# A change to a kernel

A Trainium2 kernel in raw Bass. Each change is traced through the code before it is run; then its result is given, and at the end why.

## The inputs

From the reference program:

~~~python
D_MODEL = 1024
BATCH = 1
SEQ = 256
DEPTH = 4
N_MIXERS = 3
HEAD_DIM = 64
N_HEADS = D_MODEL // HEAD_DIM
MIX_WIDTH = N_HEADS * HEAD_DIM
ROT_DIM = HEAD_DIM // 4
ROPE_THETA = 500000.0
Q_BLOCK = 128
IDX_HEADS = 8
IDX_DIM = 64
IDX_ROT = IDX_DIM // 4
TOPK_MAX = 256
DSA_BLOCK = 32
FOX_HEADS = N_HEADS
MLA_HEADS = N_HEADS
MLA_NOPE = 64
MLA_ROPE = 32
MLA_V = 64
Q_LORA = 384
KV_LORA = 256
D_FF = 2816
ALPHA = (2.0 * DEPTH) ** 0.25
BETA = (8.0 * DEPTH) ** -0.25
LN_EPS = 1e-5
RMS_EPS = 1e-6
N_DSA = (DEPTH + 2) // 3
N_FOX = (DEPTH + 1) // 3
N_MLA = DEPTH // 3
DSA_IN = 3 * MIX_WIDTH + IDX_HEADS * IDX_DIM + IDX_DIM + IDX_HEADS
FOX_IN = 3 * MIX_WIDTH + FOX_HEADS
MLA_IN = Q_LORA + KV_LORA + MLA_ROPE
DEPTH_2 = 1
ATTN_SCALE = HEAD_DIM ** -0.5
SWA_HEADS = 8
SWA_KV_HEADS = 2
SWA_WINDOW = 128
SWA_Q = SWA_HEADS * HEAD_DIM
SWA_KV = SWA_KV_HEADS * HEAD_DIM
SSM_WIDTH = 512
SSM_GROUP = 16
SSM_GROUPS = SSM_WIDTH // SSM_GROUP
SSM_STATE = 64
DT_MIN = 0.001
def setup_inputs(seed=0):
    out = dict(first_inputs(seed))
    for name, value in second_inputs(seed + 1).items():
        if name != "x":
            out[name + "_2"] = value
    return out
def setup_inputs(seed=0):
    import zlib
    import numpy as np
    out = dict(_drawn_inputs(seed))
    spreads = {}
    factors = {'mla_q_norm_g': 8.0,
     'mla_kv_norm_g': 8.0,
     'norm_mix_2': 5.933,
     'sinks_2': 44.072,
     'lam_re_2': 64.0,
     'lam_im_2': 37.856,
     'log_step_2': 39.736,
     'b_re_2': 54.056,
     'b_im_2': 53.712,
     'c_re_2': 54.224,
     'c_im_2': 53.064,
     'norm_ffn_2': 8.699,
     'norm_final_2': 7.992}
    for name, (base, spread) in spreads.items():
        noise = np.random.default_rng([zlib.crc32(name.encode()), seed]).standard_normal(out[name].shape)
        drawn = base * np.exp(spread * noise) if base else spread * noise
        out[name] = __import__('jax').numpy.asarray(drawn.astype(out[name].dtype))
    for name, factor in factors.items():
        out[name] = (out[name] * factor).astype(out[name].dtype)
    return out
~~~

## The kernel

This version passes the check below. Parts that the changes do not touch are left out, as marked.

~~~python
from contextlib import ExitStack
import numpy as np
import concourse.bass as bass
from concourse import mybir
F32 = mybir.dt.float32
F32R = mybir.dt.float32r
ALU = mybir.AluOpType
ACT = mybir.ActivationFunctionType
AX_X = mybir.AxisListType.X
P = 128
S = 256
NT = S // P
DM = 1024
KT = DM // P
# ... lines 15 to 22 left out
SLOTS = 5
# ... lines 24 to 62 left out
NORMED = dict(var_ready=2, rstd_ready=2, nmr_ready=2, xn_act=2, xn_dve=2)
TURNED = dict(t_done=4, xt_dve=4, xt_act=4, xh_ready=4, xl_ready=4, cx_ready=4)
MADE = {
    "init": TURNED,
    "norm": NORMED | TURNED,
    "final": NORMED,
    "ffn": dict(h0_done=FIT, silu_done=2 * FIT, g_made=2 * FIT, gt_done=FIT, gh_ready=FIT, gl_ready=FIT, y0_done=1, y_half=2),
# ... lines 70 to 83 left out
def stages_plan():
    plan = [dict(kind="init", c=2 * ALPHA)]
    for layer in range(DEPTH):
        mix = ("dsa", "fox", "mla", "dsa")[layer]
        plan.append(dict(kind="ffn", w=0, layer=layer, units=3 * FIT))
        plan.append(dict(kind="norm", g=3 * layer, eps=4 * LN_EPS, c=ALPHA))
# ... lines 90 to 97 left out
        plan.append(dict(kind="attn", mix=mix, layer=layer, j=layer // 3, units=units))
        plan.append(dict(kind="oproj", layer=layer, units=4))
        plan.append(dict(kind="norm", g=3 * layer + 1, eps=LN_EPS, c=2 * ALPHA))
        plan.append(dict(kind="ffn", w=1, layer=layer, units=3 * FIT))
        if layer < DEPTH - 1:
            plan.append(dict(kind="norm", g=3 * layer + 2, eps=4 * LN_EPS, c=2 * ALPHA))
    plan += [
        dict(kind="norm", g=12, eps=RMS_EPS, rms=True, lift=4 * LN_EPS),
        dict(kind="attn", mix="col", units=6),
        dict(kind="ssm_in", units=2),
        dict(kind="ssm", units=15),
        dict(kind="glu", units=2),
        dict(kind="branches", units=3),
        dict(kind="oproj2", units=4),
        dict(kind="norm", g=13, eps=RMS_EPS, rms=True),
        dict(kind="ff", units=2 * FK),
        dict(kind="final", eps=RMS_EPS, rms=True),
    ]
    unit, base = 0, {name: n for names in CREDITS.values() for name, n in names.items()}
    for n, st in enumerate(plan):
        st.setdefault("units", 0)
        st["u"] = unit
        st["base"] = dict(base)
        st["prev"] = plan[n - 1] if n else None
        st["next"] = plan[n + 1] if n + 1 < len(plan) else None
        unit += st["units"]
# ... lines 124 to 129 stand in the diff
            mla, col = st["mix"] == "mla", st["mix"] == "col"
            fills = (2 if mla else 1.5) * NH // 2
            made.update(x_filled0=int(fills), x_filled1=int(fills), x_moved0=int(fills), x_moved1=int(fills))
            made.update(qk_moved=3 * NG if mla else 8, v_moved=2 if col else 2 * NG if mla else NG)
            if st["mix"] in ("dsa", "mla"):
                made["rope_done"] = NG
        for k, n in made.items():
# ... lines 137 to 139 left out
def ring(plan, parts):
    start = {st["kind"]: st["u"] for st in plan}
    sines = next(st["u"] for st in plan if st["kind"] == "ffn" and st["layer"] == DEPTH - 1 and st["w"] == 1)
    free, held, turns = list(range(SLOTS)), {}, {}
    slot, before, nth, ahead = [], [], [], []
# ... lines 145 to 161 left out
    back = next(u for u in range(start["oproj2"], len(parts)) if slot[u] == MIXED)
# ... lines 163 to 168 left out
def filler_begin(n):
    return next(i for i in range(-1, 16) if filler_chunks(i) > 4 * n)
# ... lines 171 to 175 left out
        self.eng, self.sem, self.n = eng, sem, 0
# ... lines 177 to 184 left out
def build(nc, a, out, plan, n_units):
    T = tables()
    with ExitStack() as ctx:
# ... lines 188 to 190 left out
        def sem(name):
            if name not in sems:
                sems[name] = ctx.enter_context(nc.semaphore(name))
            return sems[name]
# ... lines 195 to 202 left out
        xT = sb("xT", [P, KT, S])
        xh = sb("xh", [P, KT, S], F32R)
        xl = sb("xl", [P, KT, S], F32R)
# ... lines 206 to 225 left out
        bias = sb("bias", [P, 3 * P])
# ... lines 227 to 235 left out
        gains = sb("gains", [P, P])
        shifts = sb("shifts", [P, P])
# ... lines 238 to 258 left out
        kr = sb("kr", [P, NT, RP])
        zf = gt[:, 0, 0:3 * NT * NH].rearrange("p (n t h) -> p n t h", n=3, t=NT)
        m8z = gt[:, 1, 0:3 * NT * NH].rearrange("p (n t h) -> p n t h", n=3, t=NT)
        ps = ctx.enter_context(nc.psum_tensor("ps", [P, 8, 512], F32))
        y = ps[:, 0:4, :].rearrange("p (t n) c -> p t n c", t=NT)
# ... lines 264 to 272 stand in the diff
            bank = ((5, 6), (7, 4))[t][k // 3]
            return ps[:, bank, (k % 3) * P:(k % 3 + 1) * P]
        def by_half(t):
            return qk_tm[:, 0:1024].rearrange("p (m t c) -> p t m c", m=2, t=NT)[:, t]
        def s_flat(t):
# ... lines 278 to 301 left out
        def qk_slot(st, i, k=0):
# ... lines 303 to 326 left out
        def cosT(j):
            o = (xn[:, :, :].rearrange("p t c -> p (t c)") if j < 8 else xT[:, :, :].rearrange("p k s -> p (k s)"))
# ... lines 329 to 357 left out
        def split_lo(dve, v):
            for u in range(split_to["lo"], min(v + 1, n_units)):
                w = widths[u]
                dve.wait_ge(sem("hi_ready"), u + 1)
                dve.tensor_tensor(lo(u)[:, 0:w], raw[:, (slot[u] + 1) % SLOTS, 0:w], hi(u)[:, 0:w].bitcast(F32),
                                  ALU.subtract).then_inc(sem("lo_ready"), 1)
            split_to["lo"] = max(split_to["lo"], v + 1)
        def split_lo_half(dve, u, h):
            assert split_to["lo"] == u
            w = widths[u] // 2
            c = slice(h * w, (h + 1) * w)
            dve.wait_ge(sem("hi_ready"), u + 1)
            last = dve.tensor_tensor(lo(u)[:, c], raw[:, (slot[u] + 1) % SLOTS, c], hi(u)[:, c].bitcast(F32), ALU.subtract)
# ... lines 371 to 376 left out
        def sources(st):
            kind, L = st["kind"], st.get("layer")
            out_ = []
            if kind == "ffn":
# ... lines 381 to 452 left out
        slot, before, nth, ahead, sines_u, mixed_u, held_u = ring(plan, [0 if u == 0 else src.shape[2] if len(src.shape) == 4 else 1
                                                                       for u, src in enumerate(units)])
# ... lines 455 to 476 left out
            return pe.matmul(o, al, bh, start=False, stop=stop, skip_group_check=True)
        def feature_major(pe, o, u, c0, kts, width, h=None, l=None, ks=None):
            h, l = (xh, xl) if h is None else (h, l)
            for k in (range(kts) if ks is None else ks):
# ... lines 481 to 489 stand in the diff
                low()
                for i, k in enumerate(ks):
                    c = i * width + c0
                    last = pe.matmul(o, xl[:, k0 + k, t * P:(t + 1) * P], hi(u)[:, c:c + n], start=False,
                                     stop=final and i == len(ks) - 1, skip_group_check=True)
                return last
            for i, k in enumerate(ks):
                if only is not None and i != only:
                    continue
                c = i * width + c0
                last = mm3(pe, o, xh[:, k0 + k, t * P:(t + 1) * P], xl[:, k0 + k, t * P:(t + 1) * P],
                           hi(u)[:, c:c + n], lo(u)[:, c:c + n], first and i == 0, final and i == len(ks) - 1)
            return last
        def down(pe, u, src, k0, t, c, ns=range(2)):
            for n in ns:
                c0 = c * DM + n * 512
                last = mm3(pe, y[:, t, n, :], src[0][:, k0 + c, t * P:(t + 1) * P], src[1][:, k0 + c, t * P:(t + 1) * P],
                           hi(u)[:, c0:c0 + 512], lo(u)[:, c0:c0 + 512], False, False)
# ... lines 508 to 513 left out
        def residual(pe, cx_ready, t, ks=range(KT)):
            pe.wait_ge(sem("cx_ready"), cx_ready + 2 * t - 2)
            for k in ks:
# ... lines 517 to 525 left out
        def _(sp):
# ... lines 527 to 530 left out
            first = raw[:, (slot[0] + 1) % SLOTS, :].rearrange("p (k h c) -> p k h c", k=4, h=2)
            for k in range(4):
                sp.dma_start(first[:, k], units[0][:, k]).then_inc(sem(f"first{k}"), 16)
# ... lines 534 to 565 left out
            for t in range(NT):
                for n in range(2):
                    c = slice(512 * n, 512 * n + 512)
# ... lines 569 to 572 left out
        def _(pool):
            def rope(buf, off, half, table, A, H, n):
# ... lines 575 to 584 left out
                pool.tensor_tensor(x1, tmp[0], tmp[1], ALU.subtract)
# ... lines 586 to 592 left out
            for st in plan:
# ... lines 594 to 601 left out
                if kind == "ffn" and u == 0:
                    pool.wait_ge(sem("consts"), N_CONSTS)
                if kind in ("norm", "final", "init") and "lift" not in st:
                    for t in range(NT):
                        if kind != "init":
                            pool.wait_ge(sem("var_ready"), b("var_ready", 0) + t + 1)
# ... lines 608 to 614 stand in the diff
                    n = st["j"]
                    pool.wait_ge(sem("ix_moved"), 2 * n + 2)
                    pool.wait_ge(sem("ix_kw"), n + 1)
                    rope(qk_tm[:, 0:1024].rearrange("p (a h d) -> p a h d", a=4, h=4), 0, 8, rope_p, 4, 4, ropes)
                    kid = qk_tm[:, 1024:1280].rearrange("p (t h d) -> p t h d", t=NT, h=2)
# ... lines 620 to 622 left out
                if kind == "ffn" and st["u"] == sines_u:
# ... lines 624 to 641 left out
                if kind == "ssm":
                    pc = Chain(pool, sem("ssm_pool"))
                    for n in range(15):
# ... lines 645 to 653 left out
                        pool.tensor_tensor(h[:, 0, :], pa[:, 0, :], pb[:, 1, :], ALU.subtract)
# ... lines 655 to 665 left out
                if kind == "attn":
# ... lines 667 to 674 left out
                    def scale(g):
# ... lines 676 to 680 left out
                    for i in range(NP):
                        scale(2 * i)
                        scale(2 * i + 1)
# ... lines 684 to 692 left out
        def _(act):
# ... lines 694 to 696 left out
            act.activation(esk[:, 0, :], mhalf[:, :], ACT.Identity)
            def steps(part):
# ... lines 699 to 704 left out
                if part == 2:
# ... lines 706 to 709 left out
                    act.activation(prm[:, CO, :], prm[:, T0, :], ACT.Sin, scale=-1.0, bias=halfpi[:, :]).then_inc(sem("prm_act"), 1)
            for st in plan:
                kind, B, u, prev = st["kind"], st["base"], st["u"], st["prev"]
                b = B.get
                def normal(t):
                    act.wait_ge(sem("nmr_ready"), b("nmr_ready", 0) + t + 1)
                    act.activation(xn[:, t, 0:512], y[:, t, 0, :], ACT.Identity, bias=nmr[:, t:t + 1],
                                   scale=rstd[:, t, 0:1]).then_inc(sem("xn_act"), 1)
                def turned(t):
                    tok = slice(t * P, (t + 1) * P)
                    for h in range(2):
                        m = 2 * t + h
                        if kind == "init" and m == 1:
                            for n in range(4):
                                act.wait_ge(sem(f"first{n}"), 16)
                                act.activation(hi(0)[:, 512 * n:512 * n + 512], raw[:, (slot[0] + 1) % SLOTS, 512 * n:512 * n + 512],
# ... lines 726 to 731 stand in the diff
                                last = act.activation(xT[:, k, tok], tb(st, t, k), ACT.Copy)
                            else:
                                last = act.activation(xT[:, k, tok], tb(st, t, k), ACT.Identity,
                                                      bias=0.0 if "rms" in st else shifts[:, g:g + 1], scale=gains[:, g:g + 1])
                        last.then_inc(sem("xt_act"), 1)
                        act.wait_ge(sem("xt_dve"), b("xt_dve", 0) + m + 1)
                        act.wait_ge(sem("xt_act"), b("xt_act", 0) + m + 1)
                        act.activation(xh[:, 4 * h:4 * h + 4, tok], xT[:, 4 * h:4 * h + 4, tok], ACT.Copy).then_inc(sem("xh_ready"), 1)
                if kind == "init":
# ... lines 741 to 743 left out
                    for h in range(2):
                        c = slice(1024 * h, 1024 * h + 1024)
# ... lines 746 to 748 left out
                if "lift" in st:
                    split_hi(act, u + 1)
                    for t in range(NT):
                        act.wait_ge(sem("lift_made"), 2 * t + 2)
                        act.activation(xT[:, :, t * P:(t + 1) * P], xn[:, t, :].rearrange("p (k s) -> p k s", k=KT), ACT.Square,
                                       accum_out=sm[:, t, 0:1]).then_inc(sem("lift_sum"), 1)
                        act.wait_ge(sem("rstd_ready"), b("rstd_ready") + 2 * t + 2)
                        act.activation(lifted(t, 0), xn[:, t, 0:512], ACT.Identity, scale=rstd[:, t, 1:2]).then_inc(sem("xn_act"), 1)
                        turned(t)
                        split_hi(act, u + 2)
                elif kind == "norm":
# ... lines 760 to 765 left out
                    if st["next"]["kind"] in ("latent", "index", "forget"):
# ... lines 767 to 771 left out
                if kind == "ffn":
# ... lines 773 to 800 left out
                if kind == "index":
# ... lines 802 to 812 left out
                    for h in range(8):
# ... lines 814 to 818 left out
                        act.activation(pr[:, h % 2, :], ps[:, 3 + h % 4, 0:3 * P], ACT.Relu, scale=0.125).then_inc(sem("ix_relu"), 1)
                if kind == "forget":
# ... lines 821 to 828 left out
                    act.activation(m8z[:, 1], m8z[:, 0], ACT.Exp, scale=-1.0).then_inc(sem("fg_a"), 1)
                    act.wait_ge(sem("fg_a"), 2)
                    act.activation(m8z[:, 2], m8z[:, 1], ACT.Ln, bias=1.0).then_inc(sem("fg_l"), 1)
                if kind == "latent":
                    split_hi(act, u + ahead[u])
                    for t in range(NT):
                        tok = slice(t * P, (t + 1) * P)
# ... lines 836 to 838 left out
                        act.activation(xn[:, t, QL:QL + KVL], ps[:, 2 * t + 1, 0:KVL], ACT.Identity, scale=rstd[:, t, 1:2]).then_inc(sem("la_cn"), 1)
                        act.wait_ge(sem("la_t"), 2 * t + 2)
                        for k in (3, 4):
                            last = act.activation(xT[:, k, tok], latent_bank(t, k), ACT.Identity, scale=gains[:, 112 + k:113 + k])
                        last.then_inc(sem("la_c"), 1)
                        act.wait_ge(sem("la_c"), 2 * t + 2)
                        act.activation(xh[:, 0:5, tok], xT[:, 0:5, tok], ACT.Copy).then_inc(sem("la_ch"), 1)
                        if t == 0:
                            split_hi(act, u + 1 + ahead[u])
                if kind == "attn":
# ... lines 849 to 873 left out
                    def exps(g):
# ... lines 875 to 878 left out
                        act.activation(pr[:, h, 0:P], s_sb[:, h, 0:P], ACT.Exp, bias=nb[:, h, 0:1],
                                       scale=sc, accum_out=sm[:, h, 0:1])
                        act.activation(pr[:, h, P:], s_sb[:, h, P:], ACT.Exp, bias=nb[:, h, 1:2],
                                       scale=sc, accum_out=sm[:, h, 1:2]).then_inc(sem("exp_done"), 1)
# ... lines 883 to 895 left out
                    else:
                        split_hi(act, u + 3 if col else unit_of(st, 1, 0))
                        if col:
                            act.wait_ge(sem("angles"), 1)
                            act.wait_ge(sem("xl_ready"), b("xl_ready"))
# ... lines 901 to 903 left out
                            act.activation(o, o, ACT.Sin, scale=-1.0, bias=halfpi[:, :]).then_inc(sem("trig"), 1)
# ... lines 905 to 909 left out
                        if col:
                            act.wait_ge(sem("trig"), 3)
                            act.activation(o, o, ACT.Sin, scale=-1.0, bias=halfpi[:, :]).then_inc(sem("trig"), 1)
# ... lines 913 to 1036 left out
                if kind == "branches":
# ... lines 1038 to 1040 left out
                    for m in range(4):
                        act.wait_ge(sem("mixed"), m + 1)
                        act.activation(xh[:, 2 * m:2 * m + 2, :], block_of(mixed, m).rearrange("p (k s) -> p k s", k=2), ACT.Copy).then_inc(sem("mix_hi"), 1)
                if kind == "ff":
# ... lines 1045 to 1053 left out
                    def high(k0):
# ... lines 1055 to 1058 left out
                        else:
                            act.wait_ge(sem("sq_done"), k0 + 1)
                            src = xT[:, 2 * j:2 * j + 2, :]
# ... lines 1062 to 1076 left out
        def _(dve):
# ... lines 1078 to 1082 left out
            def steps(part):
# ... lines 1084 to 1086 left out
                if part == 1:
                    dve.wait_ge(sem("g_t"), 1)
                    dve.tensor_copy(gains[:, 0:121], ps[:, 7, 0:121])
                    dve.tensor_copy(shifts[:, :], ps[:, 7, 128:256])
# ... lines 1091 to 1095 left out
                if part == 2:
# ... lines 1097 to 1109 left out
                    tt(R_(PHL), R_(PHR), R_(PHH), ALU.subtract).then_inc(sem("prm_ready"), 1)
                if part == 3:
# ... lines 1112 to 1121 left out
                    for out_, x1, x2_, op in ((FR, (NR, LR), (NI, LI), ALU.add), (FI, (NI, LR), (NR, LI), ALU.subtract)):
# ... lines 1123 to 1128 left out
                    for n, (g1, g2, op) in enumerate(((fr, fi, ALU.subtract), (fi, fr, ALU.add))):
# ... lines 1130 to 1132 left out
            def diagonal(c0, r, half):
                v = flat[half * 64:half * 64 + 64, c0:c0 + 1152].rearrange("p (j c) -> p j c", j=4)
                o = 1024 - c0 if c0 else 0
# ... lines 1136 to 1143 left out
            for st in plan:
# ... lines 1145 to 1158 left out
                    dve.tensor_scalar(ve[:, t, 0:1], mv[:, t, 1:2], st["eps"], None, ALU.add).then_inc(sem("var_ready"), 1)
                def normal(t):
                    dve.wait_ge(sem("rstd_ready"), b("rstd_ready", 0) + t + 1)
                    dve.scalar_tensor_tensor(out=nmr[:, t:t + 1], in0=mv[:, t, 0:1], scalar=0.0 if "rms" in st else -1.0,
                                             in1=rstd[:, t, 0:1], op0=ALU.mult, op1=ALU.mult).then_inc(sem("nmr_ready"), 1)
# ... lines 1164 to 1173 stand in the diff
                                last = dve.tensor_copy(xT[:, k, tok], tb(st, t, k))
                            else:
# ... lines 1176 to 1189 stand in the diff
                            c = slice(512 * n, 512 * n + 512)
                            dve.wait_ge(sem("hi_ready" if n == 3 else "first_hi"), 1 if n == 3 else n + 1)
                            dve.tensor_tensor(lo(0)[:, c], raw[:, (slot[0] + 1) % SLOTS, c], hi(0)[:, c].bitcast(F32),
                                              ALU.subtract).then_inc(sem("lo_ready" if n == 3 else "first_lo"), 1)
                        split_to["lo"] = 1
                    turned(0, first_low)
                    turned(1)
                    for h in range(2):
                        c = slice(1024 * h, 1024 * h + 1024)
                        dve.wait_ge(sem("hi_ready" if h else "first_hi"), 2 if h else 4)
                        dve.tensor_tensor(lo(1)[:, c], raw[:, (slot[1] + 1) % SLOTS, c], hi(1)[:, c].bitcast(F32),
                                          ALU.subtract).then_inc(sem("lo_ready" if h else "first_lo"), 1)
                    split_to["lo"] = 2
                    split_lo(dve, ahead[0] - 1)
                if "lift" in st:
                    def centred(t):
                        for n in range(2):
                            ch.link(dve.scalar_tensor_tensor(out=xn[:, t, 512 * n:512 * n + 512], in0=y[:, t, n, :], scalar=mv[:, t, 0:1],
                                                             in1=lift_gain[:, 512 * n:512 * n + 512], op0=ALU.subtract, op1=ALU.mult))
# ... lines 1209 to 1215 left out
                    def made(t):
# ... lines 1217 to 1225 left out
                    def scaled(t):
                        dve.wait_ge(sem("rstd_ready"), b("rstd_ready") + 2 * t + 2)
                        dve.wait_ge(sem("lift_made"), 2 * t + 2)
                        dve.tensor_scalar(lifted(t, 1), xn[:, t, 512:], rstd[:, t, 1:2], None, ALU.mult).then_inc(sem("xn_dve"), 1)
# ... lines 1230 to 1234 left out
                    made(0)
# ... lines 1236 to 1242 left out
                    made(1)
# ... lines 1244 to 1248 left out
                elif kind == "norm":
                    def between():
                        if prev["kind"] == "oproj" or prev["kind"] == "ffn" and ahead[u] == 3:
# ... lines 1252 to 1256 left out
                    if prev["kind"] == "oproj" or prev["kind"] == "ffn" and ahead[u] == 3:
# ... lines 1258 to 1262 left out
                    if st["next"]["kind"] in ("latent", "index", "forget"):
# ... lines 1264 to 1267 left out
                if kind == "final":
                    dve.wait_ge(sem("gain_in"), 16)
                    for t in range(NT):
# ... lines 1271 to 1280 left out
                        for n in range(2):
                            c = slice(512 * n, 512 * n + 512)
                            dve.scalar_tensor_tensor(out=xn[:, t, c], in0=y[:, t, n, :], scalar=rstd[:, t, 0:1], in1=qk_tm[:, c],
                                                     op0=ALU.mult, op1=ALU.mult).then_inc(sem("out_ready"), 1)
                if kind == "ffn":
                    A, D = ffn_units(u)
                    for i in range(FIT):
# ... lines 1288 to 1304 left out
                        dve.tensor_tensor(ol[:, c:c + 2, :], ps[:, 6, :].rearrange("p (c s) -> p c s", c=2),
                                          oh[:, c:c + 2, :].bitcast(F32), ALU.subtract).then_inc(sem("gl_ready"), 1)
# ... lines 1307 to 1356 left out
                if kind == "forget":
# ... lines 1358 to 1367 left out
                    dve.tensor_tensor(zf[:, 2], zf[:, 1], m8z[:, 2], ALU.subtract).then_inc(sem("fg_lf"), 1)
                    dve.wait_ge(sem("fg_cum"), 1)
                    ch.step(dve.tensor_copy(cum[0:16, :], ps[0:16, 7, 0:S]))
                    dve.tensor_tensor(cum[32:48, :], ps[0:16, 7, 0:S], cum[0:16, :].bitcast(F32), ALU.subtract).then_inc(sem("fg_sel"), 1)
                if kind == "latent":
# ... lines 1373 to 1392 left out
                    def moved(t):
                        tok = slice(t * P, (t + 1) * P)
# ... lines 1395 to 1399 left out
                        dve.tensor_tensor(xl[:, 0:5, tok], xT[:, 0:5, tok], xh[:, 0:5, tok].bitcast(F32), ALU.subtract).then_inc(sem("la_cl"), 1)
# ... lines 1401 to 1410 left out
                if kind == "attn":
# ... lines 1412 to 1456 left out
                    def low(i):
                        dve.wait_ge(sem("oh_ready"), b("oh_ready", 0) + i + 1)
                        dve.tensor_tensor(ol[:, i, :], ps[:, 7, 0:S], oh[:, i, :].bitcast(F32), ALU.subtract).then_inc(sem("ol_ready"), 1)
# ... lines 1460 to 1545 left out
                if kind == "ssm":
# ... lines 1547 to 1564 left out
                    def glow(q):
                        dve.wait_ge(sem("gel_hi"), q + 1)
                        dve.tensor_tensor(bl[:, q, :], acc[:, 0:S], bh[:, q, :].bitcast(F32), ALU.subtract).then_inc(sem("gel_lo"), 1)
# ... lines 1568 to 1580 left out
                    for n in range(16):
# ... lines 1582 to 1590 left out
                        dve.tensor_tensor(X[:, 1, :], X[:, 1, :], tb2[:, 0, :], ALU.subtract).then_inc(sem("w_made"), 1)
# ... lines 1592 to 1608 left out
                        if n == 15:
# ... lines 1610 to 1616 left out
                            dve.tensor_tensor(h[:, 0, :], pa[:, 0, :], pb[:, 1, :], ALU.subtract)
# ... lines 1618 to 1634 left out
                if kind == "glu":
                    def made(m):
# ... lines 1637 to 1639 left out
                    def made_low(m):
                        dve.wait_ge(sem("glu_hi"), m + 1)
                        dve.tensor_tensor(ol[:, 2 * m:2 * m + 2, :], qkT[:, m, :].rearrange("p (k s) -> p k s", k=2),
                                          oh[:, 2 * m:2 * m + 2, :].bitcast(F32), ALU.subtract).then_inc(sem("glu_lo"), 1)
                    split_lo(dve, u + 2)
                    made(0)
                    made_low(0)
                    made(1)
                    split_lo(dve, u + 3)
                    made_low(1)
                if kind == "branches":
                    split_lo(dve, u + 4)
                    dve.wait_ge(sem("gate_sig"), 12)
                    for J in range(2):
# ... lines 1654 to 1659 left out
                        for m in (2 * J, 2 * J + 1):
                            dve.wait_ge(sem("mix_hi"), m + 1)
                            dve.tensor_tensor(xl[:, 2 * m:2 * m + 2, :], block_of(mixed, m).rearrange("p (k s) -> p k s", k=2),
                                              xh[:, 2 * m:2 * m + 2, :].bitcast(F32), ALU.subtract).then_inc(sem("mix_lo"), 1)
                if kind == "ff":
                    U, D = ff_units(u)
                    def square(k0):
# ... lines 1667 to 1671 left out
                        else:
                            r = r.rearrange("p (k s) -> p k s", k=2)
                            dve.tensor_tensor(xT[:, 2 * j:2 * j + 2, :], r, r, ALU.mult).then_inc(sem("sq_done"), 1)
                    def low(k0):
                        j = k0 % 3
                        dve.wait_ge(sem("fh_ready"), k0 + 1)
                        src = ps[:, 7 - 2 * k0, :].rearrange("p (c s) -> p c s", c=2) if k0 < 2 else xT[:, 2 * j:2 * j + 2, :]
                        dve.tensor_tensor(ol[:, 2 * j:2 * j + 2, :], src, oh[:, 2 * j:2 * j + 2, :].bitcast(F32),
                                          ALU.subtract).then_inc(sem("fl_ready"), 1)
# ... lines 1681 to 1684 left out
                    low(0)
                    low(1)
                    for k0 in range(2, FK):
                        square(k0)
                        split_lo(dve, U(k0) + ahead[u])
                        low(k0)
                        split_lo(dve, U(k0) + 1 + ahead[u])
        @block.tensor
        def _(pe):
# ... lines 1694 to 1699 left out
                pe.matmul(ps[:, 0, 0:P], ones[:, :], ones[:, :], start=True, stop=True)
            def turn_norm(st, t):
                n = st["base"].get
                for h, name in ((0, "xn_act"), (1, "xn_dve")):
                    if st["kind"] == "init":
# ... lines 1705 to 1710 stand in the diff
                    for k in range(4 * h, 4 * h + 4):
                        if t and k == 6 and st["next"]["kind"] == "ff":
                            pe.wait_ge(sem("xt_act"), n("xt_act", 0) + 3)
                        src = lifted(t, h)[:, k % 4 * P:(k % 4 + 1) * P] if "lift" in st else xn[:, t, k * P:(k + 1) * P]
                        last = pe.transpose(tb(st, t, k), src, ident[:, :])
# ... lines 1716 to 1725 left out
            for st in plan:
                kind, B, u, prev = st["kind"], st["base"], st["u"], st["prev"]
                b = B.get
                def x_ready(t, h):
                    pe.wait_ge(sem("xl_ready"), b("xl_ready") - 3 + 2 * t + h)
                def high_ready(t, h):
                    pe.wait_ge(sem("xh_ready"), b("xh_ready") - 3 + 2 * t + h)
# ... lines 1733 to 1741 stand in the diff
                            pe.wait_ge(sem("gl_ready"), b("gl_ready", 0) + i)
                        for c in range(2):
                            for t in range(NT):
                                last = pe.transpose(ps[:, 6, c * S + t * P:c * S + t * P + P], gt[:, t, c * P:(c + 1) * P], ident[:, :])
                        last.then_inc(sem("gt_done"), 1)
# ... lines 1747 to 1751 left out
                    if u == 0:
                        turn_norm(prev, 0)
                        high_ready(0, 0)
# ... lines 1755 to 1762 left out
                        high_ready(1, 0)
# ... lines 1764 to 1771 left out
                        high_ready(1, 1)
                        used(up(0, 1, 1))
                    else:
                        high_ready(0, 0)
                        unit_ready(pe, A(0))
                        up(0, 0, 0)
                        high_ready(0, 1)
                        unit_ready(pe, A(0) + 1)
                        up(0, 1, 0).then_inc(sem("h0_done"), 1)
# ... lines 1781 to 1787 stand in the diff
                        for m in range(2):
                            unit_ready(pe, A(i) + m)
                            for t in range(NT):
                                if i == 1 and m == 0 and t:
# ... lines 1792 to 1834 left out
                    if "lift" not in st["next"]:
                        turn_norm(st["next"], 0)
# ... lines 1837 to 1840 left out
                if kind == "index":
                    n = st["j"]
                    for t in range(NT):
                        for m in range(2):
                            high_ready(t, m)
                            unit_ready(pe, u + m)
                            last = token_major(pe, ps[:, t, :], u + m, 0, 512, t, range(4), 512, k0=4 * m, first=m == 0,
                                               final=m == 1, low=lambda: x_ready(t, m))
                            if t == 0 and m:
                                turn_norm(prev, 1)
                                unit_ready(pe, u + 2)
                                token_major(pe, ps[:, 2, 0:72], u + 2, 0, 72, 0, range(KT), 72)
# ... lines 1853 to 1856 left out
                    used(token_major(pe, ps[:, 2, 72:144], u + 2, 0, 72, 1, range(KT), 72))
                if kind == "forget":
                    for t in range(NT):
                        for m in range(2):
                            high_ready(t, m)
                            unit_ready(pe, u + m)
                            last = token_major(pe, ps[:, t, :], u + m, 0, 512, t, range(4), 512, k0=4 * m, first=m == 0,
                                               final=m == 1, low=lambda: x_ready(t, m))
                            if t == 0 and m:
                                turn_norm(prev, 1)
                                unit_ready(pe, u + 2)
                                token_major(pe, ps[:, 3, 0:16], u + 2, 0, 16, 0, range(KT), 16)
                            if t:
                                used(last)
                    used(token_major(pe, ps[:, 3, 16:32], u + 2, 0, 16, 1, range(KT), 16))
                if kind == "latent":
                    def latents(t, m, ks):
                        high_ready(t, int(m > 0))
                        unit_ready(pe, u + m)
                        for n, (c0, w) in enumerate(((0, QL), (QL, KVL + RP))):
                            last = token_major(pe, ps[:, 2 * t + n, 0:w], u + m, c0, w, t, range(len(ks)), MLA_IN,
                                               k0=ks[0], first=m == 0, final=m == 2, low=lambda: x_ready(t, int(m > 0)))
# ... lines 1879 to 1886 left out
                    for t in range(NT):
                        for m, ks in parts:
                            last = latents(t, m, ks)
# ... lines 1890 to 1898 left out
                if kind == "attn":
# ... lines 1900 to 1902 left out
                    op = st["next"]["u"]
                    tms = [tm(q)[:, 0:2 * NT * 4 * D].rearrange("p (a t h d) -> p a t h d", a=2, t=NT, h=4) for q in range(NG)]
                    def wide(q, j, t):
# ... lines 1906 to 1910 left out
                        last = token_major(pe, ps[:, t, :], v, 0, 512, t, range(4), 512, k0=4 * j, first=j == 0, final=j == 1)
                        if t:
                            used(last)
                    def narrow(q, t, ks=range(KT)):
# ... lines 1915 to 1921 left out
                        last = token_major(pe, ps[:, 2, t * 256:(t + 1) * 256], v, 0, 256, t, range(KT), 256)
                        if t:
                            used(last)
                    def latent_q(q, t):
# ... lines 1926 to 1930 left out
                        low = (lambda: pe.wait_ge(sem("la_cl"), 2)) if q == 0 and t else None
# ... lines 1932 to 1947 left out
                    def turn(i):
# ... lines 1949 to 1957 left out
                        for k in range(2 if mla else 1):
                            bank = turn_bank(st, i, k)
# ... lines 1960 to 1972 left out
                            last.then_inc(sem(f"x_filled{bank}"), 1)
                    def scores(i):
# ... lines 1975 to 1982 left out
                        for h in range(2 if mla else 1):
                            bank = turn_bank(st, i, h)
                            pe.wait_ge(sem(f"x_moved{bank}"), b(f"x_moved{bank}", 0) + turn_nth(st, i) + 1)
# ... lines 1986 to 2026 left out
                    def ssm_input(n):
                        m, f, ks = n // 4, n // 2 % 2, range(4 * (n % 2), 4 * (n % 2) + 4)
# ... lines 2029 to 2039 left out
                    if col:
                        def first_wide(t, j):
                            high_ready(t, j)
                            unit_ready(pe, u + j)
                            last = token_major(pe, ps[:, t, :], u + j, 0, 512, t, range(4), 512, k0=4 * j, first=j == 0, final=j == 1,
                                               low=lambda: x_ready(t, j))
# ... lines 2046 to 2056 left out
                        pe.wait_ge(sem("xt_dve"), b("xt_dve"))
                        pe.wait_ge(sem("xt_act"), b("xt_act"))
# ... lines 2059 to 2085 left out
                    else:
                        if st["mix"] == "dsa":
# ... lines 2088 to 2103 left out
                            for j in range(4):
                                if j % 2 == 0:
                                    last = token_major(pe, ps[:, j // 2, :], unit_of(st, 0, 1), 0, 512, j // 2, range(4), 512, k0=4,
                                                       first=False, final=True)
# ... lines 2108 to 2305 left out
                def glu_part(m, h, ks):
                    v = next(p for p in plan if p["kind"] == "glu")["u"] + m
                    unit_ready(pe, v)
                    pe.wait_ge(sem("gel_lo"), ks[-1] + 1)
# ... lines 2310 to 2318 left out
                if kind == "ssm":
                    def chunk(c):
# ... lines 2321 to 2333 left out
                        else:
# ... lines 2335 to 2343 left out
                            last = feature_major(pe, ps[:, 6 + g % 2, f * S:(f + 1) * S], v, f * P, KT, 256,
                                                 ks=range(4 * (part % 2), 4 * (part % 2) + 4))
# ... lines 2346 to 2418 left out
                if kind == "branches":
# ... lines 2420 to 2424 left out
                    for J in range(2):
# ... lines 2426 to 2430 left out
                        for f in range(4):
                            bank = ((1, 2), (4, 5))[J][f // 2]
                            last = feature_major(pe, ps[:, bank, (f % 2) * S:(f % 2 + 1) * S], v, f * P, 4, 512, h=oh, l=ol)
                        used(last)
                if kind == "ff":
                    U, D = ff_units(u)
                    def rows(k0, t):
                        unit_ready(pe, U(k0))
                        last = token_major(pe, ps[:, 4 + t, 256 * k0:256 * k0 + 256], U(k0), 0, 256, t, range(KT), 256,
                                           low=None if k0 else lambda: x_ready(t, 1))
# ... lines 2441 to 2512 left out
~~~

## The check

Each version is built for the chip and then run in the instruction-level simulator with its race detector on. The run must end, and the outputs must be finite and agree with the reference within bounds. A version can fail by a data race, a semaphore race, a deadlock, NaN or inf, wrong values, a read of memory that it has not written, or a refusal by the build. The simulator fills memory that was never written with NaN and refuses most reads of bytes that still belong to an earlier tile. The race detector takes semaphore waits and drains, with what follows from them, as order. Queue order serves between TensorE's matmuls and transposes, except in the row-tile case below; on another engine it does not order a compute instruction's write after an earlier compute instruction's read, whatever the distance. It also counts as data races, when nothing orders them, two engines on one PSUM bank and 32-partition quadrant, reads included; two matmuls from different row tiles of one tiling mode into one bank and quadrant; and two Pool instructions in which different Q7 cores both read or both write the same 16 partitions, the cores being counted from each operand's start partition. A wait on an engine's compute instruction covers its earlier compute instructions. Most reads of SBUF or PSUM bytes last written under another tensor's name are refused, padding included.

## Change 1, to the kernel above

~~~diff
--- before.py
+++ after.py
@@ -124,6 +124,8 @@
         made = dict(MADE.get(st["kind"], {}))
         if st["kind"] == "norm" and "rms" in st:
             made.pop("cx_ready")
+        if st["kind"] == "norm" and st["next"]["kind"] == "ffn":
+            made.update(xt_act=2, xh_half=2, xt_half=2)
         if "lift" in st:
             made.update(var_ready=4, rstd_ready=4, nmr_ready=0)
         if st["kind"] == "attn":
@@ -264,9 +266,10 @@
         def tb(st, t, k):
             if t and st["next"]["kind"] == "ff":
                 return ps[:, (5, 6, 7, 6)[k // 2], (k % 2 + k // 6 * 2) * P:][:, 0:P]
-            first = 2 if t and st["next"]["kind"] == "ffn" else 4
-            bank = (first, 5, 6, 7)[k // 2]
+            bank = ((2, 3, 6, 7) if t and st["next"]["kind"] == "ffn" else (4, 5, 6, 7))[k // 2]
             return ps[:, bank, (k % 2) * P:(k % 2 + 1) * P]
+        def by_pairs(st, t):
+            return t and st["kind"] == "norm" and st["next"]["kind"] == "ffn"
         def kv_bank(q, j):
             return 7 if q == 0 and j == 2 else 2
         def latent_bank(t, k):
@@ -481,9 +484,11 @@
                 c = k * width + c0
                 last = mm3(pe, o, hi(u)[:, c:c + P], lo(u)[:, c:c + P], h[:, k, :], l[:, k, :], k == 0, k == kts - 1)
             return last
-        def token_major(pe, o, u, c0, n, t, ks, width, k0=0, first=True, final=True, only=None, low=None):
+        def token_major(pe, o, u, c0, n, t, ks, width, k0=0, first=True, final=True, only=None, low=None, middle=None):
             if low:
                 for i, k in enumerate(ks):
+                    if i == 2 and middle:
+                        middle()
                     x, c = xh[:, k0 + k, t * P:(t + 1) * P], i * width + c0
                     pe.matmul(o, x, hi(u)[:, c:c + n], start=first and i == 0, stop=False, skip_group_check=True)
                     pe.matmul(o, x, lo(u)[:, c:c + n], start=False, stop=False, skip_group_check=True)
@@ -608,7 +613,8 @@
                             pool.tensor_tensor(rstd[:, t, 0:1], ve[:, t, 0:1], mhalf[:, 0:1], ALU.pow).then_inc(sem("rstd_ready"), 1)
                         for h in range(0 if "rms" in st else 2):
                             pool.wait_ge(sem("xt_dve"), b("xt_dve", 0) + 2 * t + h + 1)
-                            pool.wait_ge(sem("xt_act"), b("xt_act", 0) + 2 * t + h + 1)
+                            if not by_pairs(st, t):
+                                pool.wait_ge(sem("xt_act"), b("xt_act", 0) + 2 * t + h + 1)
                             pool.tensor_scalar(cx[:, 4 * h:4 * h + 4, t * P:(t + 1) * P], xT[:, 4 * h:4 * h + 4, t * P:(t + 1) * P],
                                                st["c"], 1.0, ALU.mult, ALU.mult).then_inc(sem("cx_ready"), 1)
                 if kind == "index":
@@ -726,6 +732,16 @@
                                                ACT.Copy).then_inc(sem("hi_ready" if n == 3 else "first_hi"), 1)
                             split_to["hi"] = 1
                         act.wait_ge(sem("t_done"), b("t_done", 0) + m + 1)
+                        if by_pairs(st, t):
+                            for k in range(4 * h, 4 * h + 4):
+                                g = 8 * st["g"] + k
+                                if k == 4 * h + 2:
+                                    act.wait_ge(sem("xt_half"), b("xt_half", 0) + h + 1)
+                                last = act.activation(xh[:, k, tok], tb(st, t, k), ACT.Identity, bias=shifts[:, g:g + 1], scale=gains[:, g:g + 1])
+                                if k == 4 * h + 1:
+                                    last.then_inc(sem("xh_half"), 1)
+                            last.then_inc(sem("xh_ready"), 1)
+                            continue
                         for k in (4 * h + 2, 4 * h + 3):
                             g = 8 * st.get("g", 0) + k
                             if kind == "init":
@@ -1164,10 +1180,23 @@
                     dve.wait_ge(sem("nmr_ready"), b("nmr_ready", 0) + t + 1)
                     dve.tensor_scalar(xn[:, t, 512:], y[:, t, 1, :], rstd[:, t, 0:1], nmr[:, t:t + 1],
                                       ALU.mult, ALU.add).then_inc(sem("xn_dve"), 1)
+                def rest(t, h):
+                    tok = slice(t * P, (t + 1) * P)
+                    dve.wait_ge(sem("xh_ready"), b("xh_ready", 0) + 2 * t + h + 1)
+                    if by_pairs(st, t):
+                        dve.wait_ge(sem("xt_dve"), b("xt_dve", 0) + 2 * t + h + 1)
+                    dve.tensor_tensor(xl[:, 4 * h:4 * h + 4, tok], xT[:, 4 * h:4 * h + 4, tok],
+                                      xh[:, 4 * h:4 * h + 4, tok].bitcast(F32), ALU.subtract).then_inc(sem("xl_ready"), 1)
                 def turned(t, between=None, ahead_of_last=None):
                     tok = slice(t * P, (t + 1) * P)
                     for h in range(2):
                         dve.wait_ge(sem("t_done"), b("t_done", 0) + 2 * t + h + 1)
+                        if by_pairs(st, t):
+                            for k in (4 * h + 2, 4 * h + 3):
+                                g = 8 * st["g"] + k
+                                last = dve.tensor_scalar(xT[:, k, tok], tb(st, t, k), gains[:, g:g + 1], shifts[:, g:g + 1], ALU.mult, ALU.add)
+                            last.then_inc(sem("xt_half"), 1)
+                            dve.wait_ge(sem("xh_half"), b("xh_half", 0) + h + 1)
                         for k in (4 * h, 4 * h + 1):
                             g = 8 * st.get("g", 0) + k
                             if kind == "init":
@@ -1176,14 +1205,14 @@
                                 last = dve.tensor_scalar(xT[:, k, tok], tb(st, t, k), gains[:, g:g + 1],
                                                          0.0 if "rms" in st else shifts[:, g:g + 1], ALU.mult, ALU.add)
                         last.then_inc(sem("xt_dve"), 1)
-                    for h in range(2):
+                        if by_pairs(st, t):
+                            rest(t, h)
+                    for h in range(0 if by_pairs(st, t) else 2):
                         if h and between:
                             between()
                         if h and ahead_of_last:
                             ahead_of_last()
-                        dve.wait_ge(sem("xh_ready"), b("xh_ready", 0) + 2 * t + h + 1)
-                        dve.tensor_tensor(xl[:, 4 * h:4 * h + 4, tok], xT[:, 4 * h:4 * h + 4, tok],
-                                          xh[:, 4 * h:4 * h + 4, tok].bitcast(F32), ALU.subtract).then_inc(sem("xl_ready"), 1)
+                        rest(t, h)
                 if kind == "init":
                     def first_low():
                         for n in range(4):
@@ -1705,6 +1734,8 @@
                         pe.wait_ge(sem(f"x{t}_loaded"), 16 if t else 32)
                     else:
                         pe.wait_ge(sem(name), n(name, 0) + t + 1)
+                        if by_pairs(st, t) and h == 0:
+                            pe.wait_ge(sem("xn_dve"), n("xn_dve", 0) + 2)
                     if t:
                         pe.wait_ge(sem("xt_dve"), n("xt_dve", 0) + h + 1)
                         pe.wait_ge(sem("xt_act"), n("xt_act", 0) + h + 1)
@@ -1733,9 +1764,10 @@
                 if kind == "ffn":
                     A, D = ffn_units(u)
                     def up(i, m, t, only=None):
+                        middle = (lambda: high_ready(t, m)) if i == 0 and t and u else None
                         low = (lambda: x_ready(t, m)) if i == 0 and only is None else None
                         return token_major(pe, ps[:, 4 + t, :], A(i) + m, 0, 512, t, range(4), 512,
-                                           k0=4 * m, first=m == 0, final=m == 1, only=only, low=low)
+                                           k0=4 * m, first=m == 0, final=m == 1, only=only, low=low, middle=middle)
                     def gturn(i):
                         pe.wait_ge(sem("g_made"), b("g_made", 0) + 2 * i + 2)
                         if i:
@@ -1781,7 +1813,7 @@
                         turn_norm(prev, 1)
                         residual(pe, b("cx_ready"), 0)
                         for m in range(2):
-                            high_ready(1, m)
+                            pe.wait_ge(sem("xh_half"), b("xh_half") - 1 + m)
                             used(up(0, m, 1))
                     residual(pe, b("cx_ready"), 1)
                     for i in range(1, FIT):
~~~

### Trace

1. The diff, hunk by hunk.
   - Plan: a norm feeding an ffn counts `xt_act=2, xh_half=2, xt_half=2`.
   - `tb`: for t=1 with an ffn next, banks go from (2,5,6,7) to (2,3,6,7), `init` included. `by_pairs` is new.
   - `token_major`: `middle` runs before the third k.
   - Pool: `cx` drops its `xt_act` wait for by_pairs.
   - ACT: writes `xh` straight from PSUM, signalling `xh_half` and `xh_ready`.
   - DVE: `rest`; all eight k of `xT` for t=1; `xt_half`; `xl` inside the h loop.
   - PE: `turn_norm` waits `xn_dve` n+2 at h=0; `up` passes `middle`; t=1 waits `xh_half`.

2. Which stages are by_pairs? Norm g=3L+1 (next ffn w=1) and norm g=3L+2 (next ffn of layer L+1). `init` has kind "init"; the rms norms go to attn or ff. Every ffn with u>0 follows a by_pairs norm, so the `else` branch always has its `xh_half` increments. `final` has next None, but `st["kind"] == "norm"` fails before `st["next"]` is indexed.

3. Counts per by_pairs norm, from base B. t=0 on ACT gives `xt_act` 2 and `xh_ready` 2; t=1 gives `xh_half` 2, `xh_ready` 2 and no `xt_act`. DVE gives `xt_dve` 4, `xt_half` 2, and `xl_ready` 4 through `rest`. Pool gives `cx_ready` 4. These match the table. The accumulating lines 137 to 139 are left out; the engines read the first base with `b("xt_half", 0)`. In the ffn, PE waits `b("xh_half") - 1 + m`: values 1 and 2 for the first pair norm, 3 and 4 for the second.

4. Does anything still want a third `xt_act`? `turn_norm` at t=1 asks n+1 and n+2, both made by t=0. Pool asks at t=0 only. Col attn uses its own accumulated base. Nothing printed asks for more.

5. Bank 3 is y[:,1,1,:]. Can the t=1 transpose of k=2,3 overwrite it before DVE's `normal(1)` has read it? PE at h=0 waits `xn_act` n+2 for bank 2 and now `pe.wait_ge(sem("xn_dve"), n("xn_dve", 0) + 2)`. That wait covers DVE's earlier statistics reads too. The source xn[:,1,0:512] is covered by `xn_act`.

6. Could the earlier wait on `xn_dve` lock? The h=1 pass already waited for that value, after the t=1 h=0 transposes. DVE's `turned(1)` waits both t_done steps without a callback between them, so `normal(1)` must precede `turned(1)`. Its prerequisites are var, rstd and nmr, none from t=1 transposes. No cycle.

7. Banks between ACT and DVE, t=1, h=0. After t_done B+3, ACT reads k=0,1 (bank 2) and raises `xh_half` to B+1; DVE reads k=2,3 (bank 3) and raises `xt_half` to B+1. Then ACT waits `xt_half` before bank 3, and DVE waits `xh_half` before bank 2. Each increment precedes that engine's own wait, so no deadlock. For h=1, after t_done B+4, ACT starts in bank 6 and DVE in bank 7, then they swap under B+2. An engine still finishing h=0 is in bank 2 or 3, so no pair overlaps. The Trainium skill's PSUM page makes two readers of one bank and quadrant a collision, so these waits are needed; they suffice.

8. Banks 6 and 7 at t=1 h=1 were read at t=0 by DVE (k=4,5) and ACT (k=6,7). PE waits `xt_dve` and `xt_act` n+2, which cover both. Transposes into bank 6 or 7 cannot meet h=0 readers, who stay in 2 and 3.

9. `up(0, m, 1)` writes bank 5. It can now start while t=1 reading continues. Bank 5 at t=1 no longer holds a transpose; its t=0 reader was ACT with k=2,3, before `xt_act` n+1, which PE awaited in `turn_norm(prev, 1)`. Clean.

10. Operands of that `up`. For m=0 after `xh_half` B+1, i=0,1 read xh k=0,1, both written. At i=2 `middle()` waits high_ready(1,0), i.e. `xh_ready` b-1, which is the h=0 increment of t=1. Then `low()` waits `xl_ready` b-1. For m=1: k=4,5 after `xh_half` B+2, k=6,7 after `xh_ready` b, xl after `xl_ready` b. `middle` sits inside `if low`, and low is set because i==0 and only is None. The last trip holds as well.

11. `residual(pe, ..., 1)` rewrites banks 2 and 3. Pool's `cx` no longer waits for ACT. Is ACT's read of bank 3 finished? PE passed `middle` for m=1, `xh_ready` b, so all ACT reads are complete. DVE's reads precede `xt_dve`, through `cx_ready` b. The same pair frees bank 6 before `gturn`.

12. `init` at t=1 now uses bank 3 without by_pairs. ACT copies k=2,3 from it, DVE copies k=0,1 from bank 2; the banks differ. Pool's `cx` keeps the `xt_act` wait, so residual 1 comes after both. The printed warm-up uses bank 0 and the gains bank 7. Part of the u=0 branch is left out.

13. SBUF. Pool reads xT[4h:4h+4] after `xt_dve` 2t+h+1; all four k are DVE writes before that increment. `rest` reads DVE's own xT; ACT no longer vouches for it, and the added `xt_dve` wait in `rest` closes this. `xh_ready` covers ACT's four writes. Old readers of xT tok1 on Pool and ACT reach DVE through cx/xh to PE and t_done. Old PE readers of xh tok1 precede the transposes; the previous `xl` reader on DVE reaches ACT through `xl_ready`, PE and t_done.

14. Values. xh is ACT's affine result rounded to F32R; xT is DVE's affine result. xl = xT - xh restores xT even if the two affines differ in the last bits. Arithmetic order is otherwise unchanged. ACT reading PSUM with `[P,1]` gain and shift and writing F32R to SBUF is legal; DVE has one PSUM input.

15. For by_pairs `turned(1, ...)`, `between` and `ahead_of_last` are never called. The calls in 1252 to 1267 are left out. If they only hold `split_lo`, the next call catches up, since it runs from `split_to["lo"]`; a callback holding anything else would be lost. That cannot be settled here. The total of semaphores cannot be formed either; two are added.

16. Weighing: every new access printed has a closing wait. The riskiest is the bank sharing at t=1, closed by the `xt_half`/`xh_half` exchange, next to the bank 3 overwrite closed by the added `xn_dve` wait. The residue is any dropped callback, where a deadlock would be the likely form. The forecast is a pass.

Verdict before the run: it passes the check (chance of passing: 84 in 100).

### Result

The version passed the check.

## Why change 1 passed

A near version failed with a data race:

~~~text
RaceCondition: Single-core race (core 0)
READ(xT) without proper synchronization with prior op WRITE(xT) which is DVE instruction #379, but this READ is only synchronized with DVE instructions through #378.
Prior Instruction I-5360 : DVE TensorScalarPtr wait:S[xh_half]>=1 out=[dt.float32@xT_set+128:[[2048, 128], [1, 128]]] in=[dt.float32@ps_set+1024:[[4096, 128], [1, 128]], dt.float32@gains_set+8:[[128, 128], [1, 1]], dt.float32@shifts_set+8:[[128, 128], [1, 1]]] op0=AluOpType.mult reverse0=False op1=AluOpType.add reverse1=False apply_transpose=False is_tensor_scalar_addr=False is_scalar_tensor_tensor=False is_tensor_tensor_scan=False negate_second_output=False 
[cut]
~~~

From that version to this one:

~~~diff
--- before.py
+++ after.py
@@ -1184,4 +1184,6 @@
                     tok = slice(t * P, (t + 1) * P)
                     dve.wait_ge(sem("xh_ready"), b("xh_ready", 0) + 2 * t + h + 1)
+                    if by_pairs(st, t):
+                        dve.wait_ge(sem("xt_dve"), b("xt_dve", 0) + 2 * t + h + 1)
                     dve.tensor_tensor(xl[:, 4 * h:4 * h + 4, tok], xT[:, 4 * h:4 * h + 4, tok],
                                       xh[:, 4 * h:4 * h + 4, tok].bitcast(F32), ALU.subtract).then_inc(sem("xl_ready"), 1)
~~~

`rest(t, h)` was the weakest place. In the kernel before the change ACT waited `xt_dve` before it wrote `xh`, so DVE's wait on `xh_ready` also vouched for DVE's own writes to `xT`. For `by_pairs`, ACT reads PSUM directly and, of DVE's increments in that pass, waits only `xt_half`. So `xh_ready` proves k=4h+2 and 4h+3 written, but not k=4h and 4h+1, which DVE writes after `xh_half`. The line that closes this is `dve.wait_ge(sem("xt_dve"), b("xt_dve", 0) + 2 * t + h + 1)`.

The near version lacks it. Its message names the write that waits `xh_half>=1`, reading `ps_set+1024` (bank 2) with `gains_set+8` and writing `xT_set+128`. That is k=0, t=1 of norm g=1, DVE #379. The reader was synchronised only through #378, just as far as `xt_half` reaches. The reader is cut off; it is likely the `xl` subtraction.

The rule stands in the message and in the Trainium skill's VectorE page: queue order and the DRAIN do not make a same-engine read after a write safe. Stale `xT` on a chip was not run.

The trace in hindsight. The forecast was right. Step 13 decided it: "ACT no longer vouches for it, and the added `xt_dve` wait in `rest` closes this", which is the near version's fault. Step 16 ranked the bank sharing and bank 3 above it, but those waits also hold on recount: `xn_dve` n+2 before the t=1 transposes, then `xt_half`/`xh_half` B+1 and B+2 at the swaps. Steps 3, 12 and 15 met left-out lines: the base accumulation, part of the u=0 branch, and the callbacks plus the semaphore total. The pass settles these for the check: the counts agree, any dropped callback costs nothing it catches, and the semaphores fit.

To carry over. When a change takes a wait out of another engine's path, check whether that wait was the only thing ordering a VectorE read after VectorE's own earlier write. If so, look for a wait on the writer's own final increment, not on a half-way one.
